# A change to a kernel

A Trainium2 kernel in Tile. Each change is traced through the code before it is run; then its result is given, and at the end why.

## The inputs

From the reference program:

~~~python
D_MODEL = 1024
BATCH = 1
SEQ = 256
DEPTH = 2
GRID_W = 64
CTX_LEN = 256
EPS = 1e-6
N_Q_HEADS = 8
N_KV_HEADS = 2
HEAD_DIM = 64
Q_PER_KV = N_Q_HEADS // N_KV_HEADS
ATTN_WIDTH = N_Q_HEADS * HEAD_DIM
KV_WIDTH = N_KV_HEADS * HEAD_DIM
Q_BLOCK = 128
ROPE_THETA = 10000.0
POOL_WINDOWS = (2, 4, 8, 16)
POOL_GROUP = 128
POOL_WIDTH = POOL_GROUP * len(POOL_WINDOWS)
SG_GROUPS = 4
SG_GROUP_WIDTH = 128
SG_CHUNK = 128
SG_WIDTH = SG_GROUPS * SG_GROUP_WIDTH
CONV_WIDTH = 512
CONV_K = 3
EVEN_IN = ATTN_WIDTH + 2 * KV_WIDTH + POOL_WIDTH
ODD_IN = 2 * SG_WIDTH + 3 * CONV_WIDTH
MIX_WIDTH = ATTN_WIDTH + POOL_WIDTH
N_GROUPS = 4
EXPERTS_PER_GROUP = 4
N_EXPERTS = N_GROUPS * EXPERTS_PER_GROUP
TOP_K = 2
D_EXPERT = 256
ROPE_THETA_2 = 500000.0
NEG_INF = -1e30
NORM_EPS = 1e-6
POS_OFFSET_MAX = 512
PARTIAL_ROT = HEAD_DIM // 4
N_BRANCH = 4
BRANCH_W = 4 * HEAD_DIM
D_FF = 4 * D_MODEL
MLA_HEADS = 4
MLA_NOPE = 64
MLA_ROPE = 32
MLA_V = 64
MLA_Q_LORA = 256
MLA_KV_LORA = 128
def setup_inputs(seed=0):
    out = dict(first_inputs(seed))
    for name, value in second_inputs(seed + 1).items():
        if name != "x":
            out[name + "_2"] = value
    return out
def setup_inputs(seed=0):
    import zlib
    import numpy as np
    out = dict(_drawn_inputs(seed))
    spreads = {}
    factors = {'q_gain': 6.211,
     'k_gain': 5.76,
     'sg_gain': 2.795,
     'router_g_b': 8.0,
     'router_e_b': 8.0,
     'norm1_g_2': 2.725,
     'mla_q_norm_g_2': 8.0,
     'mla_kv_norm_g_2': 8.0,
     'fox_f_bias_2': 3.177,
     'final_g_2': 2.725}
    for name, (base, spread) in spreads.items():
        noise = np.random.default_rng([zlib.crc32(name.encode()), seed]).standard_normal(out[name].shape)
        drawn = base * np.exp(spread * noise) if base else spread * noise
        out[name] = __import__('jax').numpy.asarray(drawn.astype(out[name].dtype))
    for name, factor in factors.items():
        out[name] = (out[name] * factor).astype(out[name].dtype)
    return out
~~~

## The kernel

This version passes the check below. Parts that the changes do not touch are left out, as marked.

~~~python
from contextlib import ExitStack
import numpy as np
import concourse.bass as bass
import concourse.tile as tile
from concourse import mybir
from concourse.bass import ds
from concourse._compat import with_exitstack
F32 = mybir.dt.float32
F32R = mybir.dt.float32r
BF16 = mybir.dt.bfloat16
I32 = mybir.dt.int32
AF = mybir.ActivationFunctionType
# ... lines 13 to 15 left out
D = 1024
S = 256
NK = 8
EPS = 1e-6
NEG = -1.0e30
CAP = 64
# ... lines 22 to 25 left out
CT = {}
def _lay(table, sizes):
    at = 0
    for name, n in sizes:
        table[name] = (at, n)
        at += n
    return at
NPF = _lay(PF, [("c", 8), ("cc", 8), ("mod_b0", 48), ("mod_b1", 48), ("n1g", 16), ("n2g", 16),
                ("pool_scale", 4), ("sg_gain", 4), ("conv", 12), ("n1g2", 16), ("n2g2", 16),
                ("fing", 8), ("qng", 4), ("kvng", 2)])
# ... lines 36 to 44 stand in the diff
    V, A, G, T = nc.vector, nc.scalar, nc.gpsimd, nc.tensor
    es = ExitStack()
    with es:
        const = es.enter_context(tc.tile_pool(name="const", bufs=1))
        ring = es.enter_context(tc.tile_pool(name="ring", bufs=4))
        stage = es.enter_context(tc.tile_pool(name="stage", bufs=1))
        psum = es.enter_context(tc.tile_pool(name="psum", bufs=1, space=PSUM))
        def acc(name="acc"):
            return psum.tile([128, 512], F32, name=name, tag="acc", bufs=2)
        def ops(name="ops"):
            return psum.tile([128, 512], F32, name=name, tag="O", bufs=1)
        def sps(name="sps"):
            return psum.tile([128, 512], F32, name=name, tag="S", bufs=3)
        def tps(name="tps"):
            return psum.tile([128, 512], F32, name=name, tag="T", bufs=2)
        def P(name, ap):
            if probe:
                probe(name, ap)
        cst = const.tile([128, NCT], F32, name="cst")
        pf = const.tile([128, NPF], F32, name="pf")
        cb = const.tile([128, NCB], BF16, name="cb")
# ... lines 66 to 72 stand in the diff
                return cst1[:, a:a + n]
            a, n = CT[name]
            return cst[:, a:a + n]
        def F(name):
            a, n = PF[name]
# ... lines 78 to 100 stand in the diff
        def chunk(name, j, n=2048):
            t = slot_tile()
            nc.sync.dma_start(t[:, :n], I[name][j])
            return t
        def split(src, hi, lo):
            A.copy(hi, src)
            V.tensor_sub(lo, src, hi.bitcast(F32))
        stages = [stage]
        sturn = [0]
        def chunk2(name, j, n=1024):
            t = chunk(name, j, 2 * n)
            out = []
            for i in range(2):
# ... lines 114 to 119 left out
                out.append((hi, lo))
# ... lines 121 to 125 left out
        def mm3(out, ws, xs, first, last, skip=False):
# ... lines 127 to 129 left out
        def pair(shape, name, pool, bufs=1):
            return (pool.tile(shape, F32R, name=name + "h", tag=name + "h", bufs=bufs),
                    pool.tile(shape, F32R, name=name + "l", tag=name + "l", bufs=bufs))
        def token_linear(name, j0, a, done, ncol=512, alloc=acc):
            blocks = (0, 1)
            pss = {b: alloc("tm") for b in blocks}
            nh = 2048 // ncol
            for k in range(NK):
                if k % nh == 0:
                    w = chunk2(name, j0 + k // nh)
                kk = k % nh
                ww = pick(w[kk // (nh // 2)], lambda z: z[:, ncol * (kk % (nh // 2)):ncol * (kk % (nh // 2)) + ncol])
                for b in blocks:
                    for n, aa in enumerate(a):
                        at = pick(aa, lambda z: z[:, k, 128 * b:128 * b + 128])
                        ps = pss[b][:, n * ncol:n * ncol + ncol]
                        first = k == 0 and n == 0
                        T.matmul(ps, at[0], ww[0], start=first, stop=False, skip_group_check=True)
                        T.matmul(ps, at[1], ww[0], start=False, stop=False, skip_group_check=True)
                        T.matmul(ps, at[0], ww[1], start=False, stop=k == NK - 1, skip_group_check=True)
            for b in blocks:
                done(b, pss[b])
        def feature_linear(name, j, a):
            w = chunk2(name, j)
            ps = acc("fm")
            for mm in range(2):
                for k in range(NK):
# ... lines 157 to 180 stand in the diff
                A.activation(out[0][:, k], f, AF.Identity, bias=shift[:, k:k + 1])
                V.scalar_tensor_tensor(out[1][:, k], f, shift[:, k:k + 1], out[0][:, k].bitcast(F32),
                                       op0=ALU.add, op1=ALU.subtract)
        cpad = c1.tile([128, NK, 32], F32, name="cpad")
        V.memset(cpad, 0.0)
        A.activation(cpad[:, :, 0], F("c"), AF.Silu)
        A.activation(cpad[:, :, 1], F("cc"), AF.Silu)
        mods = [c1.tile([128, 48, 2], F32, name=f"mod{i}") for i in range(2)]
        selm = C("sel")
        def mod_block(layer, j, small):
            ps = acc("mps")
            for h in range(2):
                w = chunk(f"mod{layer}", 2 * j + h).rearrange("p (k n) -> p k n", k=4)
                for k in range(4):
                    T.matmul(ps[32 * k:32 * k + 32, :], cpad[:, 4 * h + k, :], w[:, k, :],
                             start=(h == 0), stop=(h == 1), tile_position=(0, 32 * k))
            ms = small.tile([128, 512], F32, name="ms", tag="ms", bufs=2)
            A.copy(ms, ps)
            p2 = acc("m2")
            for q in range(4):
                T.matmul(p2[:, 2 * q:2 * q + 2], ms[:, 128 * q:128 * q + 128], selm,
                         start=True, stop=True)
            b = F(f"mod_b{layer}")[:, 4 * j:4 * j + 4]
            V.tensor_tensor(mods[layer][:, 4 * j:4 * j + 4, :],
                            p2[:, 0:8].rearrange("p (a b) -> p a b", b=2),
                            b.unsqueeze(2).to_broadcast([128, 4, 2]), op=ALU.add)
# ... lines 207 to 213 left out
        def moe(layer, a, work, between):
            small = work
# ... lines 216 to 227 left out
            for b in range(2):
                for q in range(2):
                    tp = tps("atp")
# ... lines 231 to 236 left out
            def t(n, name):
                return small.tile([128, 2, n], F32, name=name, tag=name)
# ... lines 239 to 242 left out
            first = C("first").unsqueeze(1).to_broadcast([128, 2, 4])
# ... lines 244 to 285 left out
            sel, cw = t(16, "sel"), t(16, "cw")
            og4 = og.unsqueeze(3).to_broadcast([128, 2, 4, 4])
            V.tensor_tensor(sel.rearrange("p b (g j) -> p b g j", g=4), og4,
                            sel4.unsqueeze(2).to_broadcast([128, 2, 4, 4]), op=ALU.mult)
            V.tensor_tensor(cw.rearrange("p b (g j) -> p b g j", g=4), og4,
                            w4.unsqueeze(2).to_broadcast([128, 2, 4, 4]), op=ALU.mult)
            rp = tps("rank")
            stri = C("stri")
            T.matmul(rp[:, 0:16], stri, sel[:, 0], start=True, stop=True)
            T.matmul(rp[:, 16:32], stri, sel[:, 1], start=True, stop=False)
            T.matmul(rp[:, 16:32], ones, sel[:, 0], start=False, stop=True)
            T.matmul(rp[:, 32:48], ones, sel[:, 0], start=True, stop=False)
            T.matmul(rp[:, 32:48], ones, sel[:, 1], start=False, stop=True)
            rk = t(16, "rk")
            cn = small.tile([128, 16], F32, name="cn", tag="cn")
            V.scalar_tensor_tensor(rk, sel, 1024.0, rp[:, 0:32].rearrange("p (b n) -> p b n", b=2),
                                   op0=ALU.mult, op1=ALU.add)
            V.tensor_scalar(rk, rk, -1024.0, None, op0=ALU.add)
            V.tensor_copy(cn, rp[:, 32:48])
            P(f"cw{layer}", cw)
# ... lines 306 to 322 stand in the diff
                    for i in range(per):
                        k = per * q + i
                        m = 0
                        for b in range(2):
                            for part in (ah, al):
                                T.matmul(gp_[:, w * i:w * i + w], part[:, b, 128 * k:128 * k + 128],
                                         oh[:, b].rearrange("p e s -> p (e s)"),
                                         start=(m == 0), stop=(m == 3))
                                m += 1
                    (A.copy if q % 2 else V.tensor_copy)(
                        xg[:, per * q:per * q + per].rearrange("p k s -> p (k s)"), gp_)
                return xg
            ys = [sps("y0"), sps("y1"), sps("y2"), tps("y3")]
            def experts(x_, s0, gus, dns, spread, first, last):
                gu = acc("gu")
# ... lines 338 to 346 left out
                sg = small.tile([128, 256], F32, name="sg", tag="sg", bufs=2)
# ... lines 348 to 350 left out
                tp = tps("htp")
# ... lines 352 to 374 left out
                for m in range(NK):
                    for n in range(2):
                        T.matmul(ys[m // 2][:, S * (m % 2):S * (m % 2) + S],
                                 yg[n][:, 128 * m:128 * m + 128], back,
                                 start=(first and m % 2 == 0 and n == 0), stop=last and n == 1,
                                 skip_group_check=True)
# ... lines 381 to 385 left out
            def prepare(q):
                oh, ow = slots(4, rk[:, :, 4 * q:4 * q + 4], cw[:, :, 4 * q:4 * q + 4])
                quarter[q] = gather(oh, 4), ow
            prepare(0)
            for pair_ in range(8):
# ... lines 391 to 393 left out
                xg, ow = quarter[q]
# ... lines 395 to 408 left out
            src, dst = cnt, ov2
            for sh in (1, 2, 4, 8):
                V.tensor_copy(dst[:, 0:sh], src[:, 0:sh])
                V.tensor_tensor(dst[:, sh:], src[:, sh:], src[:, 0:16 - sh], op=ALU.add)
                src, dst = dst, src
# ... lines 414 to 439 left out
            for b in range(2):
                V.tensor_tensor(rks[:, b], picked("pk", rk[:, b].unsqueeze(1).to_broadcast(blk3)), off,
                                op=ALU.add)
                V.tensor_copy(cws_[:, b], picked("pk", cw[:, b].unsqueeze(1).to_broadcast(blk3)))
            ints = small.tile([128, 9], I32, name="ints", tag="ints")
            V.tensor_copy(ints[:, 0:1], cum[:, 15:16])
            V.tensor_copy(ints[:, 1:9], eid)
            def overflow(i, first, last):
# ... lines 448 to 450 left out
                oh, ow = slots(2, rks[:, :, 2 * i:2 * i + 2], cws_[:, :, 2 * i:2 * i + 2])
                xo = gather(oh, 2)
                def dyn(name, idx):
                    t = slot_tile()
                    nc.sync.dma_start(t, I[name][idx].rearrange("o p n -> (o p) n"))
                    return t
                experts(xo, 0, lambda h, e: dyn(f"gu{layer}", ds(eids[e] * 2 + h, 1)),
                        lambda e: dyn(f"dn{layer}", ds(eids[e], 1)),
                        lambda b: ow[:, b].rearrange("p e s -> p (e s)"), first, last)
            over = nc.values_load_multi_w_load_instructions(ints[0:1, 0:1], min_val=0, max_val=8)[1][0]
            with tc.If(over > 0):
                ys = [sps("y0"), sps("y1"), sps("y2"), tps("y3")]
                overflow(0, True, True)
                collect()
                with tc.If(over > 2):
                    ys = [sps("y0"), sps("y1"), sps("y2"), tps("y3")]
                    for i in range(1, 4):
# ... lines 468 to 497 stand in the diff
                V.tensor_reduce(ss, sq, axis=AX.X, op=ALU.add)
# ... lines 499 to 529 stand in the diff
                tp = tps("qtp")
                for j in range(4):
                    T.transpose(tp[:, 128 * j:128 * j + 128],
                                qr[:, b, 2 * j:2 * j + 2].rearrange("p h d -> p (h d)"), ident)
                (A.copy if b else V.tensor_copy)(qT[:, :, 128 * b:128 * b + 128],
# ... lines 535 to 544 stand in the diff
                        T.matmul(sp, qT[64 * g:64 * g + 64, j, 128 * b:128 * b + 128],
                                 kT[64 * g:64 * g + 64, :], start=True, stop=True)
                        mx = wk.tile([128, 3], F32, name="mx", tag="mx", bufs=4)
                        V.tensor_reduce(mx[:, 0:1], sp, axis=AX.X, op=ALU.max)
                        V.tensor_scalar(mx[:, 0:1], mx[:, 0:1], -0.125, None, op0=ALU.mult)
                        pr = wk.tile([128, 512], F32, name="p0", tag="p0", bufs=3)
                        A.activation(pr, sp, AF.Exp, bias=mx[:, 0:1], scale=0.125,
                                     accum_out=mx[:, 1:2])
                        V.reciprocal(mx[:, 2:3], mx[:, 1:2])
                        V.tensor_scalar(pr, pr, mx[:, 2:3], None, op0=ALU.mult)
# ... lines 555 to 588 stand in the diff
                    m = 2 * cj + mm
                    residual(m, ps[:, S * mm:S * mm + S], mods[0][:, 16 + m:17 + m, 0])
        P("h1", xT)
# ... lines 592 to 598 stand in the diff
        if stop == "m0":
            b1.close()
            return
# ... lines 602 to 608 stand in the diff
            sq = wk.tile([128, 8, 128], F32, name="vsq")
            A.activation(sq, vf, AF.Square)
            ss = wk.tile([128, 8], F32, name="vss")
            V.tensor_reduce(ss, sq, axis=AX.X, op=ALU.add)
            A.activation(ss, ss, AF.Sqrt, bias=epst, scale=1.0 / 128)
            V.reciprocal(ss, ss)
            V.tensor_tensor(vf, vf, ss.unsqueeze(2).to_broadcast([128, 8, 128]), op=ALU.mult)
            sgw = wk.tile([128, 4, 128], F32, name="sgw")
            nc.scalar.dma_start(sgw, I["sg_w"])
            sT = wk.tile([128, 4, S], F32, name="sT")
            for g in range(4):
                ps = tps("sgp")
                for b in range(2):
                    T.matmul(ps[:, 128 * b:128 * b + 128], vt[:, b, g], sgw[:, g], start=True, stop=True)
                V.scalar_tensor_tensor(
                    sT[:, g].rearrange("p (b t) -> p b t", b=2),
                    ps[:, :S].rearrange("p (b t) -> p b t", b=2), F("sg_gain")[:, g:g + 1],
                    B("sg_b")[:, 128 * g:128 * g + 128].unsqueeze(1).to_broadcast([128, 2, 128]),
                    op0=ALU.mult, op1=ALU.add)
            mix = pair([128, NK, S], "mix", wk)
# ... lines 629 to 631 left out
            cv = F("conv")
            for part in range(4):
                for cj in range(2):
# ... lines 635 to 637 left out
                    if part in (0, 3):
# ... lines 639 to 641 left out
                        split(f, mix[0][:, o:o + 2], mix[1][:, o:o + 2])
                    elif part == 1:
                        A.copy(hx[:, two], pv)
                    else:
                        V.tensor_tensor(z[:, two], pv, hx[:, two], op=ALU.mult)
                        for m in (2 * cj, 2 * cj + 1):
                            A.activation(zc[:, m], z[:, m], AF.Copy, scale=cv[:, 4 + m:5 + m])
                            V.scalar_tensor_tensor(zc[:, m, 1:S], z[:, m, 0:S - 1], cv[:, m:m + 1],
# ... lines 650 to 656 stand in the diff
                for mm in range(2):
                    m = 2 * cj + mm
                    residual(m, ps[:, S * mm:S * mm + S], mods[1][:, 16 + m:17 + m, 0])
# ... lines 660 to 674 stand in the diff
    V, A, G, T = nc.vector, nc.scalar, nc.gpsimd, nc.tensor
    const, ring, xT = E["const"], E["ring"], E["xT"]
    acc, sps, tps, ops, P, C, F = (E[n] for n in ("acc", "sps", "tps", "ops", "P", "C", "F"))
    ident, identb, causal, cmpm, hsel = (E[n] for n in ("ident", "identb", "causal", "cmpm", "hsel"))
    rms, split, pick, tile_of, mm3, pair = (E[n] for n in ("rms", "split", "pick", "tile_of", "mm3", "pair"))
    chunk2, token_linear, feature_linear = E["chunk2"], E["token_linear"], E["feature_linear"]
    with ExitStack() as es:
        wk = es.enter_context(tc.tile_pool(name="b2", bufs=1))
# ... lines 683 to 685 left out
        nc.scalar.dma_start(posi, I["pos"])
        V.tensor_copy(posf, posi)
        V.tensor_tensor(ang, C("inv").rearrange("p (b n) -> p b n", b=2),
                        posf.unsqueeze(2).to_broadcast([128, 2, 28]), op=ALU.mult)
# ... lines 690 to 711 left out
        def gained(gain):
            hi, lo = pair([128, NK, S], "act", wk)
            for k in range(NK):
                g = gain[:, k:k + 1]
                A.activation(hi[:, k], xT[:, k], AF.Copy, scale=g)
                V.scalar_tensor_tensor(lo[:, k], xT[:, k], g, hi[:, k].bitcast(F32), op0=ALU.mult,
# ... lines 718 to 726 stand in the diff
        stage_b = es.enter_context(tc.tile_pool(name="stage_b", bufs=1))
        E["stages"].append(stage_b)
        fxp = wk.tile([128, 2, 96], F32, name="fxp")
        G.memset(fxp, 0.0)
# ... lines 731 to 746 stand in the diff
                else:
                    V.tensor_scalar(out, ps, rt[:, b:b + 1], None, op0=ALU.mult)
            zr = at.tile([128, 2, 1088], F32, name="zr", tag="zr")
            zv = at.tile([128, 2, 536], F32, name="zv", tag="zv")
# ... lines 751 to 758 left out
            for j in range(3):
                token_linear(f"tm{l}", 2 * j, (a,), tm_done(j), alloc=sps if j == 1 else acc)
            w = chunk2(f"tr{l}", 0, 352)
            for b in range(2):
                ps = sps("tm")
# ... lines 764 to 770 left out
            def rope(x, nh, a0, half):
# ... lines 772 to 774 left out
                s_ = sinT[:, :, a0:a0 + half].unsqueeze(2).to_broadcast(shape)
# ... lines 776 to 784 left out
            kr = at.tile([128, 2, 32], F32, name="kr", tag="kr")
# ... lines 786 to 802 left out
            for b in range(2):
# ... lines 804 to 808 left out
                tp = tps("qit")
                for i in range(3):
                    src = z[:, 768 + 128 * i:896 + 128 * i] if i < 2 else dup4.rearrange("p a d -> p (a d)")
                    T.transpose(tp[:, 128 * i:128 * i + 128], src, ident)
                A.copy(qiT[:, :, 128 * b:128 * b + 128], tp[:, 0:384].rearrange("p (i t) -> p i t", i=3))
                for q in range(2):
                    tp = tps("qkt")
                    for i in range(4):
                        src = dup[:, i].rearrange("p a d -> p (a d)") if q else z[:, 128 * i:128 * i + 128]
# ... lines 818 to 823 left out
            A.activation(gate, zv[:, :, 512:524], AF.Tanh, scale=0.5)
# ... lines 825 to 827 left out
            V.tensor_tensor(fx, zv[:, :, 524:528],
                            C("fb")[:, 4 * l:4 * l + 4].unsqueeze(1).to_broadcast([128, 2, 4]), op=ALU.add)
            V.scalar_tensor_tensor(fy, fx, -1.0, fx, op0=ALU.mult, op1=ALU.min)
            A.activation(fy, fy, AF.Exp)
            A.activation(fy, fy, AF.Ln, bias=1.0)
            V.tensor_scalar(fx, fx, 0.0, None, op0=ALU.min)
            V.tensor_tensor(fxp.rearrange("p b (c h) -> p b c h", c=3)[:, :, :, 0:4],
                            fx.unsqueeze(2).to_broadcast([128, 2, 3, 4]),
                            fy.unsqueeze(2).to_broadcast([128, 2, 3, 4]), op=ALU.subtract)
            cps = tps("cum")
# ... lines 838 to 841 left out
            A.copy(c3, cps[0:96, :S])
            V.tensor_tensor(cr, cps[0:96, :S], c3, op=ALU.subtract)
            A.copy(c3[32:64], cr[32:64])
            A.copy(c3[64:96], cr[64:96])
            V.tensor_tensor(cr[64:96], cr[64:96], c3[64:96], op=ALU.subtract)
# ... lines 847 to 854 stand in the diff
            small_norm(ckv, 1, F("kvng")[:, l:l + 1])
            wu = ring.tile([128, 2048], F32, name="w", tag="w")
            nc.sync.dma_start(wu[:, :1280], I[f"mla{l}"])
# ... lines 858 to 860 left out
            for b in range(2):
                ps = acc("uq")
# ... lines 863 to 865 left out
                A.activation(mq[:, b].rearrange("p h d -> p (h d)"), ps[:, :384], AF.Copy, scale=96.0 ** -0.5)
                ps = sps("ukv")
# ... lines 868 to 870 left out
                A.copy(mv[:, b].rearrange(HD, d=64), pv[:, :, 64:128])
                G.tensor_copy(mk[:, b, :, 64:96], kr[:, b].unsqueeze(1).to_broadcast([128, 4, 32]))
# ... lines 873 to 875 left out
            for b in range(2):
                for src, dst, eng in ((mq[:, b], mqT, V.tensor_copy), (mk[:, b], mkT, A.copy)):
                    tp = tps("mqt")
# ... lines 879 to 882 left out
            for b in range(2):
                nk = 128 * (b + 1)
                dst = sc[:, 0:128] if b == 0 else sc[:, 128:384]
# ... lines 886 to 905 left out
            def best(b):
                s0, s1 = (0, 128) if b == 0 else (128, 384)
                src = sc[:, s0:s1]
                for r in range(8):
# ... lines 910 to 912 left out
                    src = scw[:, s0:s1]
# ... lines 914 to 959 left out
            flip = [0]
            def attend(score, vals, po, mask=None, gates=None, guard=False, first=True, last=True):
# ... lines 962 to 965 left out
                for g in range(2):
                    if mask is None:
                        for c0 in (0, 256):
                            T.matmul(sp[g][:, c0:c0 + 128], identb, causal, start=False, stop=c0 > 0,
                                     skip_group_check=True)
# ... lines 971 to 987 left out
                for g in range(2):
# ... lines 989 to 995 left out
                    tp = tps("ptp")
# ... lines 997 to 1061 left out
            tp = tps("cpt")
# ... lines 1063 to 1094 left out
            for n in (2, 1, 0, 3):
                gts = []
                for q in range(4):
# ... lines 1098 to 1100 left out
                    gts.append(gt)
                w = chunk2(f"wb{l}", n)
                for q in range(4):
                    ps = acc("lf")
# ... lines 1105 to 1113 left out
            mx2 = pair([128, NK, S], "act", wk)
            for q in range(4):
                z = mixs[q].rearrange("p (m t) -> p m t", m=2)
                hi, lo = pick(mx2, lambda z: z[:, 2 * q:2 * q + 2])
                A.activation(hi, z, AF.Copy, scale=0.5)
                V.scalar_tensor_tensor(lo, z, 0.5, hi.bitcast(F32), op0=ALU.mult, op1=ALU.subtract)
            for cj in range(4):
                ps = feature_linear(f"wo{l}", cj, mx2)
                V.tensor_tensor(xT[:, 2 * cj:2 * cj + 2].rearrange("p m t -> p (m t)"), ps,
                                xT[:, 2 * cj:2 * cj + 2].rearrange("p m t -> p (m t)"), op=ALU.add)
            P(f"xa{l}", xT)
            ph.close()
# ... lines 1126 to 1132 stand in the diff
            def up(cj):
                ps = feature_linear(f"up{l}", cj, a)
                hr = ml.tile([128, 2, S], F32, name="hr", tag="hr", bufs=2)
                hf = hr.rearrange("p m t -> p (m t)")
                A.activation(hf, ps, AF.Relu)
                V.tensor_tensor(hf, hf, hf, op=ALU.mult)
                hid[cj] = pair([128, 2, S], "hid", ml, bufs=2)
                split(hr, hid[cj][0], hid[cj][1])
            def down(cj):
                w = chunk2(f"dw{l}", cj)
                hp = hid.pop(cj)
# ... lines 1144 to 1155 left out
            for q in range(4):
                xs = xT[:, 2 * q:2 * q + 2].rearrange("p m t -> p (m t)")
                dr = ml.tile([128, 2, S], F32, name="dr", tag="dr", bufs=2)
                V.tensor_tensor(dr, dn[q].rearrange("p (m t) -> p m t", m=2),
                                r2.unsqueeze(1).to_broadcast([128, 2, S]), op=ALU.mult)
# ... lines 1161 to 1167 stand in the diff
def host_layout(inp):
    f = lambda n: np.ascontiguousarray(np.asarray(inp[n]))
    W = {}
    def stat(w):
# ... lines 1172 to 1184 left out
    pb = np.zeros((128, NPB), np.float32)
    def put(t, table, name, v):
        at, n = table[name]
        t[:, at:at + n] = v
    mod_b = f("mod_b")
    conv = f("conv_w")[0][:, 0]
    for name, v in (("c", fm(f("c"))), ("cc", fm(f("c_ctx"))), ("mod_b0", fm(mod_b[0])),
                    ("mod_b1", fm(mod_b[1])), ("n1g", fm(f("norm1_g"))), ("n2g", fm(f("norm2_g"))),
# ... lines 1193 to 1197 left out
    qg, kg = f("q_gain")[0], f("k_gain")[0]
# ... lines 1199 to 1203 left out
    xT = lambda x: x[0].T.reshape(NK, 128, S).transpose(1, 0, 2)
# ... lines 1205 to 1222 left out
    ow = f("odd_w_in")[0]
# ... lines 1224 to 1236 left out
    fmc = np.concatenate([FOX + r(0, 256), FOX + r(256, 512), MLA + r(0, 256)])
    uq, ukv = f("mla_w_uq_2"), f("mla_w_ukv_2")
    for l in range(2):
# ... lines 1240 to 1245 left out
        W[f"mla{l}"] = np.concatenate([kcols(uq[l]), ukv[l]], 1)
        cw = f("nsa_cmp_w_2")[l].reshape(2, 16, 128, 64)
        ck = cw[0].transpose(1, 0, 2)
        W[f"cmpk{l}"] = np.concatenate([ck, ck], 2).reshape(128, 2048)
# ... lines 1250 to 1256 left out
    c1 = np.zeros((128, NC1), np.float32)
    p, q = r(128)[:, None], r(128)[None, :]
    put(c, CT, "ident", p == q)
    put(c, CT, "ones", 1.0)
# ... lines 1261 to 1267 stand in the diff
        tok = b * 128 + r(128)
        row = (tok // 64).astype(np.float32)[:, None] * inv
        col = (tok % 64).astype(np.float32)[:, None] * inv
        row, col = row.astype(np.float64), col.astype(np.float64)
        cs.append(np.concatenate([np.cos(row), np.cos(row), np.cos(col), np.cos(col)], 1))
        sn.append(np.concatenate([-np.sin(row), np.sin(row), -np.sin(col), np.sin(col)], 1))
    put(c1, C1T, "cos2d", np.concatenate(cs, 1))
    put(c1, C1T, "sin2d", np.concatenate(sn, 1))
    band = np.zeros((S, 4, S), np.float32)
    for g, wd in enumerate((2, 4, 8, 16)):
        for tt in range(S):
            lo, hi = max(tt - wd // 2, 0), min(tt + wd - wd // 2, S)
            band[lo:hi, g, tt] = 1.0 / (hi - lo)
            band[tt, g, tt] -= 1.0
    W["band"] = band.reshape(2, 128, 4, S).transpose(1, 2, 0, 3)
    put(c1, C1T, "slot", np.broadcast_to(r(CAP)[None], (128, CAP)))
    th = np.float32(500000.0)
    fr = lambda n: (th ** (-np.arange(0, n, 2, dtype=np.float32) / np.float32(n))).astype(np.float32)
    put(c, CT, "inv", np.tile(np.concatenate([fr(16), fr(32), fr(8)]), 2)[None])
    put(c1, C1T, "first", np.array([4.0, 3.0, 2.0, 1.0])[None])
    cm = np.concatenate([(16 * r(15)[None] + 31 <= p + 128 * b) for b in range(2)], 1)
    cmask = np.zeros((128, 32), np.float32)
    cmask[:, :30] = cm
    put(c, CT, "cmask", cmask)
# ... lines 1292 to 1298 left out
def kernel(**inputs):
# ... lines 1300 to 1303 left out
    I = {n: nc.dram_tensor(n, a.shape, mybir.dt.from_np(a.dtype), kind="ExternalInput").ap()
# ... lines 1305 to 1310 left out
~~~

## The check

Each version is built for the chip and then run in the instruction-level simulator with its race detector on. The run must end, and the outputs must be finite and agree with the reference within bounds. A version can fail by a data race, a semaphore race, a deadlock, NaN or inf, wrong values, a read of memory that it has not written, or a refusal by the build. The simulator fills memory that was never written with NaN and refuses most reads of bytes that still belong to an earlier tile. Tile gives a tile its slot at its first write; tiles of one tag take their slots in the order in which the code first writes them, while other ready work may be reordered; a deadlock over slots is found when the kernel is built. The race detector takes semaphore waits and drains, with what follows from them, as order. Queue order serves between TensorE's matmuls and transposes, except in the row-tile case below; on another engine it does not order a compute instruction's write after an earlier compute instruction's read, whatever the distance. It also counts as data races, when nothing orders them, two engines on one PSUM bank and 32-partition quadrant, reads included; two matmuls from different row tiles of one tiling mode into one bank and quadrant; and two Pool instructions in which different Q7 cores both read or both write the same 16 partitions, the cores being counted from each operand's start partition. A wait on an engine's compute instruction covers its earlier compute instructions. Most reads of SBUF or PSUM bytes last written under another tensor's name are refused, padding included.

## Change 1, to the kernel above

~~~diff
--- before.py
+++ after.py
@@ -36,9 +36,9 @@
 NPB = _lay(PB, [("qg", 64), ("kg", 64), ("sg_b", 512), ("rb0", 20), ("rb1", 20),
                 ])
 NCT = _lay(CT, [("ident", 128), ("ones", 128), ("tri", 512), ("inv", 56), ("cmask", 32),
-                ("fb", 8)])
+                ("fb", 8), ("sel", 2)])
 C1T = {}
-NC1 = _lay(C1T, [("stri", 128), ("sel", 2), ("cos2d", 128), ("sin2d", 128), ("slot", 64), ("first", 4)])
+NC1 = _lay(C1T, [("stri", 128), ("cos2d", 128), ("sin2d", 128), ("slot", 64), ("first", 4)])
 NCB = 128 + 128 + 30 + 512
 def build(tc, I, O, stop=None, probe=None):
     nc = tc.nc
@@ -66,7 +66,6 @@
         xT = const.tile([128, NK, S], F32, name="xT")
         nc.scalar.dma_start(pf, I["pf"])
         nc.scalar.dma_start(cst, I["cst"])
-        nc.scalar.dma_start(xT, I["xT"])
         def C(name):
             if name in C1T:
                 a, n = C1T[name]
@@ -78,23 +77,18 @@
             return pf[:, a:a + n]
         b1 = ExitStack()
         c1 = b1.enter_context(tc.tile_pool(name="c1", bufs=1))
-        ring_b = b1.enter_context(tc.tile_pool(name="ring_b", bufs=4))
+        ring_b = b1.enter_context(tc.tile_pool(name="ring_b", bufs=6))
         pb = c1.tile([128, NPB], F32, name="pb")
         cst1 = c1.tile([128, NC1], F32, name="cst1")
-        nc.scalar.dma_start(pb, I["pb"])
-        nc.scalar.dma_start(cst1, I["cst1"])
         def B(name):
             a, n = PB[name]
             return pb[:, a:a + n]
         ident, ones = C("ident"), C("ones")
         epst = const.tile([128, 1], F32, name="epst")
         V.memset(epst, EPS)
-        cbf = c1.tile([128, NCB], F32, name="cbf")
-        nc.scalar.dma_start(cbf, I["cbf"])
-        G.tensor_copy(cb, cbf)
         identb, causal, cmpm, hsel = cb[:, 0:128], cb[:, 128:256], cb[:, 256:286], cb[:, 286:798]
         turn = [0]
-        rings = [ring, ring_b]
+        rings = [ring, ring_b, ring, ring_b, ring_b]
         def slot_tile():
             turn[0] = (turn[0] + 1) % len(rings)
             return rings[turn[0]].tile([128, 2048], F32, name="w", tag="w")
@@ -157,24 +151,34 @@
                     mm3(ps[:, S * mm:S * mm + S], tile_of(w[mm], k), pick(a, lambda z: z[:, k]),
                         k == 0, k == NK - 1)
             return ps
-        def rms(x, nk, out, small, dim):
+        def rms(x, nk, small, dim, after=None):
             ps = tps("nps")
+            tb = small.tile([128, 1], F32, name="tb", tag="tb", bufs=2)
+            A.activation(tb, x[:, 0, 0:1], AF.Sqrt, bias=epst, scale=0.0)
             for k in range(nk):
                 sq = small.tile([128, S], F32, name="sq", tag="sq", bufs=3)
                 A.activation(sq, x[:, k], AF.Square)
-                T.matmul(ps[:, :S], ones, sq, start=(k == 0), stop=(k == nk - 1))
-            A.activation(out, ps[:, :S], AF.Sqrt, bias=epst, scale=1.0 / dim)
-            V.reciprocal(out, out)
+                for b in range(2):
+                    T.matmul(ps[:, b:b + 1], sq[:, 128 * b:128 * b + 128], ones[:, 0:1],
+                             start=(k == 0 and b == 0), stop=(k == nk - 1), skip_group_check=True)
+            rc = small.tile([128, 2], F32, name="rc", tag="rc", bufs=2)
+            A.activation(rc, ps[:, 0:2], AF.Sqrt, bias=epst, scale=1.0 / dim)
+            if after:
+                A.activation(tb, rc[:, 0:1], after, scale=0.0)
+            V.reciprocal(rc, rc)
+            dg = small.tile([128, S], F32, name="dg", tag="dg")
+            for b in range(2):
+                V.tensor_scalar(dg[:, 128 * b:128 * b + 128], ident, rc[:, b:b + 1], None, op0=ALU.mult)
+            rb = tps("rb")
+            T.matmul(rb[:, :S], ones, dg, start=True, stop=True)
+            return rc, rb[:, :S]
         def modulate(x, gain, shift, out, small):
-            r = small.tile([128, S], F32, name="rstd", tag="rstd", bufs=2)
-            rms(x, NK, r, small, D)
+            _, r = rms(x, NK, small, D, after=AF.Exp)
             for k in range(NK):
                 V.scalar_tensor_tensor(out[:, k], x[:, k], gain[:, k:k + 1], r,
                                        op0=ALU.mult, op1=ALU.mult)
                 A.activation(out[:, k], out[:, k], AF.Identity, bias=shift[:, k:k + 1])
-        def modulate2(x, gain, shift, out, small):
-            r = small.tile([128, S], F32, name="rstd", tag="rstd", bufs=2)
-            rms(x, NK, r, small, D)
+        def modulate2(x, r, gain, shift, out, small):
             for k in range(NK):
                 f = small.tile([128, S], F32, name="nf", tag="nf", bufs=2)
                 V.scalar_tensor_tensor(f, x[:, k], gain[:, k:k + 1], r, op0=ALU.mult, op1=ALU.mult)
@@ -306,17 +310,19 @@
             between()
             def slots(n, ranks, weights):
                 shape = [128, n, CAP]
-                oh = small.tile([128, 2, n, CAP], F32R, name="oh", tag=f"oh{n}", bufs=2)
-                ow = small.tile([128, 2, n, CAP], F32, name="ow", tag=f"ow{n}", bufs=2)
+                oh = small.tile([128, 2, n, CAP], F32R, name="oh", tag="oh", bufs=2)
+                ow = small.tile([128, 2, n, CAP], F32, name="ow", tag="ow", bufs=2)
                 for b in range(2):
                     V.tensor_tensor(oh[:, b], C("slot").unsqueeze(1).to_broadcast(shape),
                                     ranks[:, b].unsqueeze(2).to_broadcast(shape), op=ALU.is_equal)
                     V.tensor_tensor(ow[:, b], oh[:, b].bitcast(F32),
                                     weights[:, b].unsqueeze(2).to_broadcast(shape), op=ALU.mult)
                 return oh, ow
+            flip = [0]
             def gather(oh, n):
                 w = n * CAP
-                xg = small.tile([128, NK, w], F32, name="xg", tag=f"xg{n}", bufs=2 if n == 4 else 1)
+                flip[0] ^= 1
+                xg = small.tile([128, NK, w], F32, name="xg", tag="xg" if flip[0] else "a")
                 per = 512 // w
                 for q in range(NK // per):
                     gp_ = (ops if q % 2 else acc)("gps")
@@ -468,30 +474,20 @@
                         overflow(i, i == 1, i == 3)
                     collect()
         with tc.tile_pool(name="l0", bufs=1) as wk:
-            ctxT = wk.tile([128, NK, S], F32, name="ctxT", tag="band")
-            nc.scalar.dma_start(ctxT, I["ctxT"])
+            n1 = F("n1g")
+            nc.scalar.dma_start(xT, I["xT"])
+            _, rx = rms(xT, NK, wk, D)
             for j in range(4):
                 mod_block(0, j, wk)
-            n1 = F("n1g")
             G0 = mod_gain(0, 1, 0, n1[:, 0:8], "G0")
             G0c = mod_gain(0, 1, 1, n1[:, 0:8], "G0c")
-            ac = pair([128, NK, S], "mix", wk)
-            modulate2(ctxT, G0c, mods[0][:, 0:8, 1], ac, wk)
             a = pair([128, NK, S], "a", wk)
-            modulate2(xT, G0, mods[0][:, 0:8, 0], a, wk)
-            kc = wk.tile([128, 2, 2, 64], F32, name="kc")
-            qk = wk.tile([128, 2, 10, 64], F32, name="qk")
+            modulate2(xT, rx, G0, mods[0][:, 0:8, 0], a, wk)
+            qq = wk.tile([128, 2, 8, 64], F32, name="qq", tag="qq")
+            kk = wk.tile([128, 4, 2, 64], F32, name="kk", tag="kk")
             va = wk.tile([128, 4, 128], F32, name="va")
             pt = wk.tile([128, 2, 512], F32, name="pt")
-            def kv_done(b, ps):
-                for n, dst in ((0, kc[:, b]), (1, qk[:, b, 8:10])):
-                    V.tensor_copy(dst, ps[:, 256 * n:256 * n + 128].rearrange("p (h d) -> p h d", d=64))
-                    A.copy(va[:, 2 * n + b], ps[:, 256 * n + 128:256 * n + 256])
-            token_linear("ein_kv", 0, (ac, a), kv_done, ncol=256)
-            token_linear("ein_q", 0, (a,), lambda b, ps: V.tensor_copy(
-                qk[:, b, 0:8], ps.rearrange("p (h d) -> p h d", d=64)), alloc=sps)
-            token_linear("ein_p", 0, (a,), lambda b, ps: A.copy(pt[:, b], ps))
-            def head_rms(x, n, tag):
+            def head_rms(x, n, gain, tag):
                 sq = wk.tile([128, n, 64], F32, name="hsq" + tag, tag="hsq" + tag)
                 A.activation(sq, x, AF.Square)
                 ss = wk.tile([128, n], F32, name="hss" + tag)
@@ -499,31 +495,47 @@
                 A.activation(ss, ss, AF.Sqrt, bias=epst, scale=1.0 / 64)
                 V.reciprocal(ss, ss)
                 V.tensor_tensor(x, x, ss.unsqueeze(2).to_broadcast([128, n, 64]), op=ALU.mult)
-            kcf = kc.rearrange("p b h d -> p (b h) d")
-            head_rms(kcf, 4, "c")
-            V.tensor_tensor(kcf, kcf, B("kg").unsqueeze(1).to_broadcast([128, 4, 64]), op=ALU.mult)
-            head_rms(qk.rearrange("p b h d -> p (b h) d"), 20, "q")
-            V.tensor_tensor(qk[:, :, 0:8].rearrange("p b h d -> p b h d"), qk[:, :, 0:8],
-                            B("qg").unsqueeze(1).unsqueeze(1).to_broadcast([128, 2, 8, 64]), op=ALU.mult)
-            V.tensor_tensor(qk[:, :, 8:10], qk[:, :, 8:10],
-                            B("kg").unsqueeze(1).unsqueeze(1).to_broadcast([128, 2, 2, 64]), op=ALU.mult)
-            qr = wk.tile([128, 2, 10, 64], F32, name="qr")
-            tmp = wk.tile([128, 2, 10, 64], F32, name="rtmp", tag="hsqq")
-            for b in range(2):
+                V.tensor_tensor(x, x, gain.unsqueeze(1).to_broadcast([128, n, 64]), op=ALU.mult)
+            def rope2d(out, x, n, b, tag):
+                tmp = wk.tile([128, n, 64], F32, name="rtmp" + tag, tag="hsq" + tag)
                 def rs(z):
                     return z.rearrange("p h (r s i) -> p h r s i", r=2, s=2)
                 cs_ = C("cos2d")[:, 64 * b:64 * b + 64].unsqueeze(1)
                 sn_ = rs(C("sin2d")[:, 64 * b:64 * b + 64].unsqueeze(1))
-                V.tensor_tensor(qr[:, b], qk[:, b], cs_.to_broadcast([128, 10, 64]), op=ALU.mult)
+                V.tensor_tensor(out, x, cs_.to_broadcast([128, n, 64]), op=ALU.mult)
                 for s_ in range(2):
-                    V.tensor_tensor(rs(tmp[:, b])[:, :, :, s_], rs(qk[:, b])[:, :, :, 1 - s_],
-                                    sn_[:, :, :, s_].to_broadcast([128, 10, 2, 16]), op=ALU.mult)
-                V.tensor_tensor(qr[:, b], qr[:, b], tmp[:, b], op=ALU.add)
+                    V.tensor_tensor(rs(tmp)[:, :, :, s_], rs(x)[:, :, :, 1 - s_],
+                                    sn_[:, :, :, s_].to_broadcast([128, n, 2, 16]), op=ALU.mult)
+                V.tensor_tensor(out, out, tmp, op=ALU.add)
+            token_linear("ein_q", 0, (a,), lambda b, ps: V.tensor_copy(
+                qq[:, b], ps.rearrange("p (h d) -> p h d", d=64)), alloc=sps)
+            ctxT = wk.tile([128, NK, S], F32, name="ctxT", tag="band")
+            nc.sync.dma_start(ctxT, I["ctxT"])
+            nc.sync.dma_start(pb, I["pb"])
+            nc.sync.dma_start(cst1, I["cst1"])
+            _, rctx = rms(ctxT, NK, wk, D)
+            ac = pair([128, NK, S], "mix", wk)
+            modulate2(ctxT, rctx, G0c, mods[0][:, 0:8, 1], ac, wk)
+            head_rms(qq.rearrange("p b h d -> p (b h) d"), 16, B("qg"), "q")
+            qr = wk.tile([128, 2, 8, 64], F32, name="qr")
+            for b in range(2):
+                rope2d(qr[:, b], qq[:, b], 8, b, "q")
+            def kv_done(b, ps):
+                for n in range(2):
+                    V.tensor_copy(kk[:, 2 * n + b],
+                                  ps[:, 256 * n:256 * n + 128].rearrange("p (h d) -> p h d", d=64))
+                    A.copy(va[:, 2 * n + b], ps[:, 256 * n + 128:256 * n + 256])
+            token_linear("ein_kv", 0, (ac, a), kv_done, ncol=256)
+            head_rms(kk.rearrange("p b h d -> p (b h) d"), 8, B("kg"), "k")
+            kr = wk.tile([128, 2, 2, 64], F32, name="kr")
+            for b in range(2):
+                rope2d(kr[:, b], kk[:, 2 + b], 2, b, "k")
+            token_linear("ein_p", 0, (a,), lambda b, ps: A.copy(pt[:, b], ps))
             qT = wk.tile([128, 4, S], F32, name="qT")
             kT = wk.tile([128, 512], F32, name="kT")
             tp = tps("ktp")
             for b in range(4):
-                src = kc[:, b] if b < 2 else qr[:, b - 2, 8:10]
+                src = kk[:, b] if b < 2 else kr[:, b - 2]
                 T.transpose(tp[:, 128 * b:128 * b + 128], src.rearrange("p h d -> p (h d)"), ident)
             V.tensor_copy(kT, tp)
             for b in range(2):
@@ -535,10 +547,29 @@
                                                  tp.rearrange("p (j t) -> p j t", j=4))
             P("qT", qT)
             P("kT", kT)
-            mix = pair([128, NK, S], "mix", wk)
+            mix = pair([128, NK, S], "a", wk)
+            band = wk.tile([128, 4, 2, S], F32, name="band", tag="band")
+            nc.scalar.dma_start(band, I["band"])
+            pw = wk.tile([128, 4, 128], F32, name="pw")
+            nc.scalar.dma_start(pw, I["pool_w"])
+            pd = wk.tile([128, 4, S], F32, name="pd", tag="qq")
+            for g in range(4):
+                ps = acc("pdp")
+                for b in range(2):
+                    T.matmul(ps[:, :S], pt[:, b, 128 * g:128 * g + 128], band[:, g, b], start=(b == 0),
+                             stop=(b == 1))
+                V.tensor_copy(pd[:, g], ps[:, :S])
+                ps = acc("pwp")
+                T.matmul(ps[:, :S], pw[:, g], pd[:, g], start=True, stop=True)
+                psc = F("pool_scale")[:, g:g + 1]
+                A.activation(mix[0][:, 4 + g], ps[:, :S], AF.Copy, scale=psc)
+                V.scalar_tensor_tensor(mix[1][:, 4 + g], ps[:, :S], psc, mix[0][:, 4 + g].bitcast(F32),
+                                       op0=ALU.mult, op1=ALU.subtract)
             for j in range(4):
+                for i in range(2):
+                    mod_block(0, 4 + 2 * j + i, wk)
                 op_ = ops("o0")
-                pts = []
+                ptj = wk.tile([128, 2, 4, S], F32, name="p0T", tag="mixh" if j % 2 else "mixl")
                 for b in range(2):
                     for g in range(2):
                         sp = sps("s0")
@@ -555,34 +586,16 @@
                         tp = tps("p0t")
                         for q in range(4):
                             T.transpose(tp[:, 128 * q:128 * q + 128], pr[:, 128 * q:128 * q + 128], ident)
-                        if b == 0:
-                            pts.append(wk.tile([128, 4, S], F32, name="p0T", tag="p0T", bufs=2))
-                        (A.copy if g else V.tensor_copy)(pts[g][:, :, 128 * b:128 * b + 128],
+                        (A.copy if g else V.tensor_copy)(ptj[:, g, :, 128 * b:128 * b + 128],
                                                          tp.rearrange("p (q t) -> p q t", q=4))
                 for q in range(4):
                     for g in range(2):
-                        T.matmul(op_[64 * g:64 * g + 64, :S], va[:, q, 64 * g:64 * g + 64], pts[g][:, q],
+                        T.matmul(op_[64 * g:64 * g + 64, :S], va[:, q, 64 * g:64 * g + 64], ptj[:, g, q],
                                  start=(q == 0), stop=(q == 3), tile_position=(0, 64 * g))
                 split(op_[:, :S], mix[0][:, j], mix[1][:, j])
-            band = wk.tile([128, 4, 2, S], F32, name="band", tag="band")
-            nc.scalar.dma_start(band, I["band"])
-            pw = wk.tile([128, 4, 128], F32, name="pw")
-            nc.scalar.dma_start(pw, I["pool_w"])
-            pd = wk.tile([128, 4, S], F32, name="pd")
-            for g in range(4):
-                ps = acc("pdp")
-                for b in range(2):
-                    T.matmul(ps[:, :S], pt[:, b, 128 * g:128 * g + 128], band[:, g, b], start=(b == 0),
-                             stop=(b == 1))
-                V.tensor_copy(pd[:, g], ps[:, :S])
-                ps = acc("pwp")
-                T.matmul(ps[:, :S], pw[:, g], pd[:, g], start=True, stop=True)
-                psc = F("pool_scale")[:, g:g + 1]
-                A.activation(mix[0][:, 4 + g], ps[:, :S], AF.Copy, scale=psc)
-                V.scalar_tensor_tensor(mix[1][:, 4 + g], ps[:, :S], psc, mix[0][:, 4 + g].bitcast(F32),
-                                       op0=ALU.mult, op1=ALU.subtract)
-            for j in range(4, 12):
-                mod_block(0, j, wk)
+            cbf = wk.tile([128, NCB], F32, name="cbf", tag="qT")
+            nc.sync.dma_start(cbf, I["cbf"])
+            G.tensor_copy(cb, cbf)
             for cj in range(4):
                 ps = feature_linear("eout", cj, mix)
                 for mm in range(2):
@@ -592,7 +605,7 @@
         n2 = F("n2g")
         with tc.tile_pool(name="m0", bufs=1) as wk:
             G20 = mod_gain(0, 4, 0, n2[:, 0:8], "G20")
-            a = wk.tile([128, NK, S], F32, name="a")
+            a = wk.tile([128, NK, S], F32, name="a", tag="a")
             modulate(xT, G20, mods[0][:, 24:32, 0], a, wk)
             moe(0, a, wk, lambda: [mod_block(1, j, wk) for j in range(4)])
         P("h2", xT)
@@ -602,7 +615,8 @@
         with tc.tile_pool(name="l1", bufs=1) as wk:
             G1 = mod_gain(1, 1, 0, n1[:, 8:16], "G1")
             a = pair([128, NK, S], "a", wk)
-            modulate2(xT, G1, mods[1][:, 0:8, 0], a, wk)
+            _, rx = rms(xT, NK, wk, D)
+            modulate2(xT, rx, G1, mods[1][:, 0:8, 0], a, wk)
             vt = wk.tile([128, 2, 4, 128], F32, name="vt")
             token_linear("oin_v", 0, (a,), lambda b, ps: A.copy(vt[:, b], ps.rearrange("p (g c) -> p g c", g=4)))
             vf = vt.rearrange("p b g c -> p (b g) c")
@@ -650,7 +664,7 @@
                                                    zc[:, m, 1:S], op0=ALU.mult, op1=ALU.add)
                             V.scalar_tensor_tensor(zc[:, m, 0:S - 1], z[:, m, 1:S], cv[:, 8 + m:9 + m],
                                                    zc[:, m, 0:S - 1], op0=ALU.mult, op1=ALU.add)
-            for j in range(4, 12):
+            for j in range(4, 10):
                 mod_block(1, j, wk)
             for cj in range(4):
                 ps = feature_linear("oout", cj, mix)
@@ -660,15 +674,15 @@
         P("h3", xT)
         with tc.tile_pool(name="m1", bufs=1) as wk:
             G21 = mod_gain(1, 4, 0, n2[:, 8:16], "G21")
-            a = wk.tile([128, NK, S], F32, name="a")
+            a = wk.tile([128, NK, S], F32, name="a", tag="a")
             modulate(xT, G21, mods[1][:, 24:32, 0], a, wk)
-            moe(1, a, wk, lambda: None)
+            moe(1, a, wk, lambda: [mod_block(1, j, wk) for j in (10, 11)])
         P("h4", xT)
         if stop == "m1":
             b1.close()
             return
         b1.close()
-        rings.pop()
+        rings[:] = [ring]
         block2(tc, I, O, locals())
 def block2(tc, I, O, E):
     nc = tc.nc
@@ -718,9 +732,10 @@
                                        op1=ALU.subtract)
             return hi, lo
         def row_scale():
+            rc, rb = rms(xT, NK, wk, D)
             r = wk.tile([128, S], F32, name="rstd", tag="rstd", bufs=2)
-            rms(xT, NK, r, wk, D)
-            return r
+            A.copy(r, rb)
+            return rc, r
         tri = C("tri").rearrange("p (b t) -> p b t", b=2)
         HD = "p (h d) -> p h d"
         HB = "p b (h d) -> p b h d"
@@ -731,16 +746,10 @@
         for l in range(2):
             g1_ = F("n1g2")[:, 8 * l:8 * l + 8]
             a = gained(g1_)
-            r1 = row_scale()
+            rt, r1 = row_scale()
             oT = pair([128, 8, S], "oT", wk)
             ph = ExitStack()
             at = ph.enter_context(tc.tile_pool(name=f"at{l}", bufs=1))
-            tp = tps("rtp")
-            rt = at.tile([128, 2], F32, name="rt", tag="rt")
-            for b in range(2):
-                T.transpose(tp[:, 128 * b:128 * b + 128], r1[:, 128 * b:128 * b + 128], ident)
-            for b in range(2):
-                V.tensor_copy(rt[:, b:b + 1], tp[:, 128 * b:128 * b + 1])
             def scaled(out, ps, b, eng):
                 if eng is A:
                     A.activation(out, ps, AF.Copy, scale=rt[:, b:b + 1])
@@ -847,8 +856,7 @@
             A.copy(c3[64:96], cr[64:96])
             iw = zv[:, :, 528:536]
             def small_norm(x, nk, gain):
-                r = at.tile([128, S], F32, name="rsm", tag="rsm")
-                rms(x, nk, r, at, 128 * nk)
+                _, r = rms(x, nk, wk, 128 * nk)
                 for k in range(nk):
                     V.scalar_tensor_tensor(x[:, k], x[:, k], gain[:, k:k + 1], r, op0=ALU.mult, op1=ALU.mult)
             small_norm(cq, 2, F("qng")[:, 2 * l:2 * l + 2])
@@ -1126,7 +1134,7 @@
             ph = ExitStack()
             ml = ph.enter_context(tc.tile_pool(name=f"ml{l}", bufs=1))
             a = gained(F("n2g2")[:, 8 * l:8 * l + 8])
-            r2 = row_scale()
+            _, r2 = row_scale()
             V.tensor_tensor(r2, r2, r2, op=ALU.mult)
             dn = [sps("d0"), sps("d1"), sps("d2"), tps("d3")]
             hid = {}
@@ -1161,7 +1169,7 @@
                 V.tensor_tensor(xs, xs, dr.rearrange("p m t -> p (m t)"), op=ALU.add)
             ph.close()
             P(f"xb{l}", xT)
-        r = row_scale()
+        _, r = rms(xT, NK, wk, D)
         for k in range(NK):
             V.scalar_tensor_tensor(xT[:, k], xT[:, k], F("fing")[:, k:k + 1], r, op0=ALU.mult, op1=ALU.mult)
             nc.sync.dma_start(O["out"][k], xT[:, k])
@@ -1261,7 +1269,7 @@
     t = r(S)[None, :]
     put(c, CT, "tri", np.concatenate([(p <= t), (p + 128 <= t)], 1))
     put(c1, C1T, "stri", p < q)
-    put(c1, C1T, "sel", np.concatenate([p % 32 == 0, p % 32 == 1], 1))
+    put(c, CT, "sel", np.concatenate([p % 32 == 0, p % 32 == 1], 1))
     inv = (10000.0 ** (-np.arange(0, 32, 2, dtype=np.float32) / np.float32(32))).astype(np.float32)
     cs, sn = [], []
     for b in range(2):
~~~

### Trace

1. The hunks, in order.
 - `NCT`/`NC1`: "sel" moves from `cst1` to `cst`.
 - DMA: the loads of `xT`, `pb`, `cst1` and `cbf` leave the prologue. `ring_b` grows from 4 to 6 bufs, `rings` gets five entries, and `cbf` leaves pool c1.
 - `rms`: column sums in PSUM tag "T", `rc` [128,2], a diagonal `dg`, a second T tile `rb`; `modulate` and `modulate2` read PSUM.
 - moe: tags `oh`, `ow` merged; `xg` alternates between tags "xg" and "a".
 - l0: q and k work in new tiles `qq`, `kk`, `kr`; `mix` goes into tag "a", `ptj` into `mixh`/`mixl`, `pd` into `qq`, `cbf` into `qT`; pool and mod blocks reordered.
 - m0, l1, m1: `a` gets tag "a"; mod blocks 10 and 11 of layer 1 move into moe.
 - block2: `rings[:] = [ring]`, `rt` becomes `rc`, `small_norm` uses `wk`, the last norm reads PSUM.
 - host: "sel" is put into `c`.

2. "sel". `selm = C("sel")` runs before `cst1` is loaded. `C` tests `if name in C1T` first, and "sel" is no longer there, so it yields `cst[:, a:a + n]`, loaded by `nc.scalar.dma_start(cst, I["cst"])`. The host writes `put(c, CT, "sel", ...)` at the matching offset 864, width 2. The values agree.

3. Late loads. Who reads `pb` or `cst1` before the sync DMAs? The code before them has `rms(xT)`, `mod_block(0, 0..3)`, `mod_gain`, `modulate2` and `ein_q`. These read `pf`, `cst`, `cpad` and `epst`. `head_rms` and `rope2d` are only defined there, and their calls, with `B("qg")` and `C("cos2d")`, come after `nc.sync.dma_start(cst1, I["cst1"])`. `xT` is loaded just before `rms(xT, ...)`. `cb` is filled at the end of l0; `identb` and `causal` have their printed readers in block2. All writes precede their reads.

4. `rms` arithmetic. For k=0, b=0: lhsT is `sq[:, 0:128]`, rhs is `ones[:, 0:1]`, out is `ps[:, 0:1]` with start. The start clears the bank's written bits. For k=0, b=1, column 1 has its bit clear, so it overwrites; the Trainium skill's page on PSUM states this overwrite where the bit is clear. For k=1 to 7 both columns add. Could b=1 run before the starting matmul, to be cleared by it? Both need the same `sq`, they are written in that order, and TensorE matmuls land in issue order; the scheduler takes the earlier one first at equal readiness. Even if column 1's bit were cleared at k=0, its error would need the start to come second, which nothing printed causes.

5. `rc` = 1/sqrt(sum/dim + eps), per token on partitions. `dg[k, 128b+t] = ident[k,t]*rc[k,b]`. `T.matmul(rb[:, :S], ones, dg)` gives `rc[t,b]` at column 128b+t on every partition, one non-zero term per sum, so the old broadcast `out` is recovered. The moving width is 256 and the output 1 KiB, inside one bank.

6. The `tb` activations. `scale=0.0` gives sqrt(eps), then exp(0); both finite, and `tb` is never read afterwards. Operands are [128,1] in SBUF. The `after` read of `rc` precedes the in-place reciprocal on V, a dependence that Tile tracks.

7. PSUM operands. `V.scalar_tensor_tensor(f, x[:, k], gain..., r)` has one PSUM tensor, `r`, and one SBUF tensor; two PSUM tensors would break the PSUM page's rule, and there is one. `A.copy(r, rb)` reads PSUM legally. No Pool instruction touches these tiles.

8. Tag T, two slots. l0: ps(x) takes slot 0, rb(x) slot 1; `ein_q` and the mod blocks use S and acc. ps(ctx) reuses slot 0, and rb(ctx) finds a slot free, since its `dg` follows the last read of ps(ctx). In m0, `modulate` ends before `tps("atp")`. In block2 `dn` takes `tps("d3")` after `r2` was copied out; the final `rms` follows the `dr` reads. Does any later T tile have to precede a reader of `rb`? In `small_norm` the readers follow at once. No cycle.

9. `rt` now is an `rc` with two bufs. Per layer: `row_scale` takes rc#1, the `cq` norm rc#2, the `ckv` norm rc#3, which needs rc#1 or rc#2 released. The printed users of `rt` are in `scaled`, used by the `tm` and `tr` linears, all before `small_norm(cq...)`. Some lines after are left out; no printed one there names `rt`. `wk` outlives `at`, so lifetime is sound. The old copy through a transpose gave the same per-token values.

10. l0 tiles. `kk[:, 2*n+b]`: n=0 gives context blocks 0,1, n=1 gives own blocks 2,3. `va` uses the same index. `kT` takes `kk[:, b]` for b<2, then `kr[:, 0..1]`, so keys and values align at q=0..3. The k gain now covers eight heads in one call, the q gain sixteen. `rope2d` with n=8 or 2: `rs(x)` is [128,n,2,2,16], both halves of `tmp` are written for s_=0,1 before the add. Shapes agree.

11. Slot sharing in l0. `ctxT` (8 KiB) then `band` (8 KiB): the last `ctxT` read is in `modulate2`. `mix` in `ah`/`al` is first written in the pool loop, after `ein_p` read `a`. `ptj` is 2·4·256·4 = 8192 bytes, the size of `mixh`. j=0 takes `mixl`, whose `ac` was read last by `ein_kv`; j=1 `mixh`; j=2 waits for j=0's matmuls; j=3 for j=1's. Each `ptj` is written for g, b in {0,1}, all four q, hence fully before `ptj[:, g, q]` is read. `pd` follows `qq`, whose last reader is `rope2d`. `cbf` (3192 bytes) fits `qT` (4096), free after the score matmuls.

12. moe. Gather calls: q=0 takes "xg", q=1 "a", q=2 "xg", q=3 "a"; overflow 0 "xg", then 1 "a", 2 "xg", 3 "a". The "a" slot holds the modulated input, which the gather no longer needs: it reads `ah`, `al`. Some lines using `a` are left out, but they stand before `between()` as far as printed. Sizes: 8·256·4 = 8192 equals `a`. The 128-wide overflow tiles fit the larger slot and read what they wrote. Merged `oh`/`ow` keep two slots, as one quarter and its successor need.

13. Modulation blocks. m1 needs `mods[1]` 24:40, blocks 6 to 9, made by `range(4, 10)`. Blocks 10 and 11 (40:48) come from `between()`, before `slots`; the last gate is applied in `collect()`. Layer 0 blocks 4+2j+i cover 4..11 before `residual`. `acc` has two slots and each block uses two in sequence.

14. Rings. First calls take indices 1,2,3,4,0: b, a, b, b, a. Each tile is released after its own chunk's use. In block2 `(turn+1) % 1` is 0, so only `ring` is used after c1 closes.

15. Space. `ring_b` adds 16384 and c1 loses 3192. In l0 the removed tags are kc 1024, qk 5120, hsqc 1024, hsqq 5120, qr 5120, p0T 8192, pd 4096, rstd 2048 = 31744; added are 4096+2048+4096+2048+4096+1024+1024 = 18432. The net is 16384−3192−13312 = −120 bytes, apart from tiny padded tiles of about 100 bytes. m0 loses 8 KiB and 4 KiB of `xg`, 4 KiB of `oh2`/`ow2`, and 1 KiB net of rstd against `dg`: the net is about −4 KiB. l1 grows by about 12 KiB, but its printed tiles come to far less than l0's. m1 gains `ms`, which m0 already had. The full total cannot be formed, as stage sizes are left out.

16. Weighing. No fault followed from the printed lines. The riskiest new access is `rt` held in a two-slot tag across two later norms, closed by `scaled` being used only before `small_norm(cq, ...)`. Next are the "a" slot's reuse and near-equal l0 space, closed by step 12 and the sum of step 15. The forecast is a pass.

Verdict before the run: it passes the check (chance of passing: 83 in 100).

### Result

The version passed the check.

## Why change 1 passed

A near version read memory that it had not written, or went out of bounds:

~~~text
RuntimeError: Attempt to read data for sbuf tensor cst1_80 (id: 11) accessed memory that's uninitialized
~~~

From that version to this one:

~~~diff
--- before.py
+++ after.py
@@ -37,7 +37,7 @@
                 ])
 NCT = _lay(CT, [("ident", 128), ("ones", 128), ("tri", 512), ("inv", 56), ("cmask", 32),
-                ("fb", 8)])
+                ("fb", 8), ("sel", 2)])
 C1T = {}
-NC1 = _lay(C1T, [("stri", 128), ("sel", 2), ("cos2d", 128), ("sin2d", 128), ("slot", 64), ("first", 4)])
+NC1 = _lay(C1T, [("stri", 128), ("cos2d", 128), ("sin2d", 128), ("slot", 64), ("first", 4)])
 NCB = 128 + 128 + 30 + 512
 def build(tc, I, O, stop=None, probe=None):
@@ -1270,5 +1270,5 @@
     put(c, CT, "tri", np.concatenate([(p <= t), (p + 128 <= t)], 1))
     put(c1, C1T, "stri", p < q)
-    put(c1, C1T, "sel", np.concatenate([p % 32 == 0, p % 32 == 1], 1))
+    put(c, CT, "sel", np.concatenate([p % 32 == 0, p % 32 == 1], 1))
     inv = (10000.0 ** (-np.arange(0, 32, 2, dtype=np.float32) / np.float32(32))).astype(np.float32)
     cs, sn = [], []
~~~

The easiest place to break was the late load of `cst1`. `nc.sync.dma_start(cst1, I["cst1"])` now stands after `ein_q`, while `mod_block(0, j, wk)` runs for j = 0 to 3 earlier. Each such block multiplies by `selm`, obtained from `C("sel")`, and `C` picks `cst1` whenever `if name in C1T` holds.

The line that keeps it right is `("fb", 8), ("sel", 2)` in `NCT`, with "sel" gone from `NC1`. `C` then returns columns 864 to 865 of `cst`, loaded in the prologue by `nc.scalar.dma_start(cst, I["cst"])`. The host line `put(c, CT, "sel", ...)` fills those columns.

The near version differs only in these places: "sel" stayed in `C1T`. Its message, `sbuf tensor cst1_80 (id: 11) accessed memory that's uninitialized`, names the tensor but not the reader. The reader is likely the first `T.matmul(p2[:, 2 * q:2 * q + 2], ..., selm)`, the earliest printed use of `cst1`. In the kernel before the change, `cst1` was loaded in the prologue, ahead of every block.

The deciding rule, that a read of unwritten memory is refused, comes from the check and the message. The other readers of `cst1` and `pb` in l0, `rope2d` and `head_rms`, are called after the loads.

The trace in hindsight. One step is false, without effect on the forecast: step 1 says that `a` gets tag "a" in l1 too, but there `a = pair([128, NK, S], "a", wk)` is unchanged, with tags "ah" and "al"; only in m0 and m1 is `tag="a"` now written out. Steps 2 and 3 decided it: step 2 placed "sel" in `cst` at offset 864 (128+128+512+56+32+8), and step 3 listed what runs before the `cst1` load. The sums in step 15 recount to 31744, 18432 and −120 bytes.

Step 4's "the scheduler takes the earlier one first at equal readiness" is a guess about the builder. Steps 9, 12, 13 and 15 rest in part on left-out lines: the uses of `scaled`, the readers of `a` in moe, the body of `collect`, and the stage sizes. The pass settles that none of these broke the checked run.

To carry over. When a constant table's load is moved later, list every lookup into that table that executes before the new load, including views taken early such as `selm`. Check that the on-chip layout and the host's `put` move together.
